# A change to a kernel

A Trainium2 kernel in raw Bass. Each change is traced through the code before it is run; then its result is given, and at the end why.

## The inputs

From the reference program:

~~~python
D_MODEL = 1024
BATCH = 1
SEQ = 2048
DEPTH = 1
N_MIXERS = 2
NORM_EPS = 1e-6
GLA_HEADS = 4
GLA_DK = D_MODEL // 2
GLA_DV = D_MODEL
GLA_DK_HEAD = GLA_DK // GLA_HEADS
GLA_DV_HEAD = GLA_DV // GLA_HEADS
GLA_RANK = 16
GLA_TAU = 16.0
GLA_CHUNK = 64
GLA_IN = 2 * GLA_DK + GLA_DV + GLA_RANK + GLA_DV
DSW_HEADS = 16
DSW_HEAD_DIM = D_MODEL // DSW_HEADS
DSW_WIDTH = DSW_HEADS * DSW_HEAD_DIM
DSW_GROUPS = ((128, 1), (512, 4), (2048, 16))
N_GROUPS = len(DSW_GROUPS)
DSW_IN = N_GROUPS * 3 * DSW_WIDTH + DSW_WIDTH
REL_BUCKETS = 32
REL_MAX_DIST = 2048
CTX_LEN = 256
GRID_W = 64
D_MIX = D_MODEL
D_ATTN = D_MIX // 2
D_CONV = D_MIX - D_ATTN
HEAD_DIM = 64
N_Q_HEADS = D_ATTN // HEAD_DIM
N_KV_HEADS = 2
GROUP = N_Q_HEADS // N_KV_HEADS
ROPE_AXIS_DIM = HEAD_DIM // 2
ROPE_THETA = 10000.0
Q_BLOCK = 128
CONV_WIDTH = 31
CONV_PAD = (CONV_WIDTH - 1) // 2
EPS = 1e-6
Q_LO, Q_HI = 0, D_ATTN
K_LO, K_HI = Q_HI, Q_HI + N_KV_HEADS * HEAD_DIM
D_IN = ZC_HI
def setup_inputs(seed=0):
    out = dict(first_inputs(seed))
    for name, value in second_inputs(seed + 1).items():
        if name != "x":
            out[name + "_2"] = value
    return out
def setup_inputs(seed=0):
    import zlib
    import numpy as np
    out = dict(_drawn_inputs(seed))
    spreads = {}
    factors = {'ctx_2': 8.0,
     'b_mod_2': 4.063,
     'norm_w_2': 3.521,
     'q_norm_w_2': 8.0,
     'k_norm_w_2': 8.0,
     'conv_b_2': 8.0,
     'conv_ln_w_2': 4.416,
     'conv_ln_b_2': 8.0,
     'b_pw_2': 8.0}
    for name, (base, spread) in spreads.items():
        noise = np.random.default_rng([zlib.crc32(name.encode()), seed]).standard_normal(out[name].shape)
        drawn = base * np.exp(spread * noise) if base else spread * noise
        out[name] = __import__('jax').numpy.asarray(drawn.astype(out[name].dtype))
    for name, factor in factors.items():
        out[name] = (out[name] * factor).astype(out[name].dtype)
    return out
~~~

## The kernel

This version passes the check below. Parts that the changes do not touch are left out, as marked.

~~~python
from contextlib import ExitStack
import numpy as np
import concourse.bass as bass
from concourse import mybir
F32 = mybir.dt.float32
F32R = mybir.dt.float32r
U32 = mybir.dt.uint32
ALU = mybir.AluOpType
ACT = mybir.ActivationFunctionType
AX_X = mybir.AxisListType.X
ds = bass.ds
P = 128
SEQ, D = 2048, 1024
KT = D // P
TB = 512
NB = SEQ // TB
NT = TB // P
EPS = 1e-6
UP = 1
# ... lines 20 to 36 left out
def pools(nc, ctx, phase):
    def sb(name, shape, dt=F32):
        return ctx.enter_context(nc.sbuf_tensor(f"{phase}_{name}", shape, dt))
    def ps(name, shape, dt=F32):
        return ctx.enter_context(nc.psum_tensor(f"{phase}_{name}", shape, dt))
    made = []
    starters = (nc.sync, nc.scalar, nc.vector, nc.gpsimd, nc.tensor)
    def sem(name):
        made.append(nc.alloc_semaphore(f"{phase}_{name}"))
# ... lines 46 to 49 left out
def modulation(nc, d, keep):
    with ExitStack() as ctx:
# ... lines 52 to 74 left out
        with nc.Block() as block:
            @block.sync
            def _(sp):
# ... lines 78 to 84 left out
            def _(act):
# ... lines 86 to 101 left out
            def _(pe):
# ... lines 103 to 124 left out
            def _(dve):
# ... lines 126 to 156 left out
def gla_block(nc, d, keep):
# ... lines 158 to 160 left out
    with ExitStack() as ctx:
# ... lines 162 to 231 left out
        with nc.Block() as block:
            @block.sync
            def _(sp):
# ... lines 235 to 244 left out
                with sp.Fori(0, NB) as b:
# ... lines 246 to 251 left out
                    with sp.Fori(0, 2) as g:
                        for s in range(4):
# ... lines 254 to 256 left out
                            if s == 1:
                                sp.wait_ge(y_done, UP + b * 8 + 8)
                                sp.dma_start(xtok[:, ds(g * 2, 2), :], x[:, ds(((b + 1) % NB) * NT + g * 2, 2), :]).then_inc(x_landed, 16)
# ... lines 260 to 263 left out
                sp.wait_ge(h1_stored, UP + 16 * NB)
                for s in range(4):
                    sp.wait_ge(w_landed[s], UP + 16 * (8 * NB + 1))
            @block.gpsimd
            def _(pool):
# ... lines 269 to 285 left out
                with pool.Fori(0, NB) as b:
# ... lines 287 to 302 left out
            def _(pe):
                def gemm(group, s, banks=G, first_wait=None, between=None):
                    pe.wait_ge(w_rest[s], UP + group + 1)
                    for k in range(KT):
                        if k == BETWEEN_AT and between is not None:
                            between()
                        if first_wait is not None:
# ... lines 310 to 375 left out
                with pe.Fori(0, NB) as b:
# ... lines 377 to 434 left out
            def _(act):
# ... lines 436 to 471 left out
                with act.Fori(0, NB) as b:
# ... lines 473 to 562 left out
            def _(dve):
# ... lines 564 to 605 left out
                with dve.Fori(0, NB) as b:
# ... lines 607 to 689 left out
                dve.wait_ge(h1, UP + 8 * NB)
# ... lines 691 to 693 left out
TAPS, PAD = 31, 15
LAG = 16
CONV_AT = TB + LAG
def context_keys(nc, d, keep):
    NC = CTX // P
    with ExitStack() as ctx:
# ... lines 700 to 709 left out
        kraw, ksq, kms, krs, kt = (sb(n, [P, CTX]) for n in ("kraw", "ksq", "kms", "krs", "kt"))
# ... lines 711 to 719 left out
        with nc.Block() as block:
            @block.sync
            def _(sp):
# ... lines 723 to 731 left out
            def _(act):
# ... lines 733 to 748 left out
                act.wait_ge(v_done, UP + 1)
                act.activation(vraw[:], BV[:, 0:CTX], ACT.Copy).then_inc(v_read, 1)
                act.wait_ge(kstep, UP + 1)
                act.activation(krs[:], kms[:], ACT.Ln).then_inc(ln, 1)
                act.wait_ge(ln, UP + 2)
                act.activation(krs[:], krs[:], ACT.Exp, scale=-0.5).then_inc(rs0, 1)
                act.wait_ge(vt, UP + 1)
                act.activation(vout[:], BT[:, 0:CTX].rearrange("p (t i) -> p t i", t=NC), ACT.Copy).then_inc(v_out, 1)
            @block.vector
            def _(dve):
                dve.wait_ge(sq, UP + NC)
                dve.tensor_scalar(st[:, 1, :], st[:, 0, :], 1.0 / D, EPS, ALU.mult, ALU.add).then_inc(ms, 1)
                dve.wait_ge(whi, UP + 1)
                dve.tensor_tensor(w_lo[:], w[:], w_hi[:].bitcast(F32), ALU.subtract).then_inc(wlo, 1)
                dve.wait_ge(rs0, UP + 1)
                newton_rsqrt(dve, st[:, 2, :], st[:, 1, :], st[:, 3, :], step, 0)
                dve.wait_ge(step, UP + 4)
                for t in range(NC):
                    dve.tensor_scalar(xc[:, t, :], xc[:, t, :], st[:, 2, t:t + 1], None, ALU.mult).then_inc(xn, 1)
                for c in range(KT):
                    dve.wait_ge(um, UP + c + 1)
                    dve.tensor_copy(u_hi[:, c, :], u[:, c, :]).then_inc(hi, 1)
                    dve.wait_ge(hi, UP + c + 1)
                    dve.tensor_tensor(u_lo[:, c, :], u[:, c, :], u_hi[:, c, :].bitcast(F32), ALU.subtract).then_inc(lo, 1)
                dve.wait_ge(ssum, UP + 1)
                dve.tensor_scalar(kms[:], BS[:, 0:CTX], 1.0 / HD, EPS, ALU.mult, ALU.add).then_inc(kstep, 1)
                dve.wait_ge(rs0, UP + 2)
                newton_rsqrt(dve, krs[:], kms[:], kt[:], step, 4)
                dve.wait_ge(step, UP + 8)
                dve.wait_ge(k_read, UP + 2)
                dve.scalar_tensor_tensor(kraw[:], kraw[:], cols[:, at_kw:at_kw + 1], krs[:], ALU.mult, ALU.mult).then_inc(k_out, 1)
            @block.tensor
            def _(pe):
                pe.wait_ge(xn, UP + NC)
                for c in range(KT):
                    if c >= 2:
                        pe.wait_ge(um, UP + c - 1)
                    for t in range(NC):
                        last = pe.transpose(XT[c % 2][:, P * t:P * (t + 1)], xc[:, t, P * c:P * (c + 1)], ident[:])
                    last.then_inc(xt, 1)
                pe.wait_ge(wlo, UP + 1)
                for bank, done, col0 in ((BK, k_done, 0), (BV, v_done, P)):
                    for k in range(KT):
                        pe.wait_ge(lo, UP + k + 1)
                        for n, (a, b) in enumerate(((w_hi, u_hi), (w_hi, u_lo), (w_lo, u_hi))):
                            last = pe.matmul(bank[:, 0:CTX], a[:, k, col0:col0 + P], b[:, k, :], start=(k == 0 and n == 0),
                                             stop=(k == KT - 1 and n == 2))
                    last.then_inc(done, 1)
                pe.wait_ge(ones_landed, UP + 16)
                pe.wait_ge(k_read, UP + 1)
                pe.matmul(BS[:, 0:CTX], head_ones[:], ksq[:], start=True, stop=True).then_inc(ssum, 1)
                pe.wait_ge(v_read, UP + 1)
                for t in range(NC):
                    last = pe.transpose(BT[:, P * t:P * (t + 1)], vraw[:, P * t:P * (t + 1)], ident[:])
                last.then_inc(vt, 1)
def projections(nc, d, keep):
    NW = 22
# ... lines 806 to 811 stand in the diff
        u_hi = [sb(f"u_hi{i}", [P, KT, TB], F32R) for i in range(2)]
        u_lo = [sb(f"u_lo{i}", [P, KT, TB], F32R) for i in range(2)]
        hbuf = sb("hbuf", [P, KT, TB])
        w_raw = [sb(f"w_raw{s}", [P, KT, P]) for s in range(4)]
        w_hi = [sb(f"w_hi{s}", [P, KT, P], F32R) for s in range(2)]
        w_lo = [sb(f"w_lo{s}", [P, KT, P], F32R) for s in range(2)]
        UB = 2 * LAG
        conv_in = sb("conv_in", [P, 4, UB + SEQ + PAD])
        CW = TB + LAG
        conv_acc = sb("conv_acc", [P, 4, CW])
        conv_w = sb("conv_w", [P, 4, TAPS])
        rot_t, head_ones, ones = sb("rot_t", [P, P]), sb("head_ones", [P, P]), sb("ones", [P, P])
        cos, sin = sb("cos", [P, TB]), sb("sin", [P, TB])
        ga, gt = sb("ga", [P, 2, TB]), sb("gt", [P, 2, TB])
        qraw = sb("qraw", [P, 6, TB])
        conv_rows = qraw[0:TAPS, 4, :]
        qsq = sb("qsq", [P, TB])
        qms, qrs, qt = sb("qms", [P, 2, TB]), sb("qrs", [P, 2, TB]), sb("qt", [P, TB])
        G = [ps(f"bank_g{i}", [P, TB]) for i in range(2)]
        BN, BS, BR, BV = (ps(n, [P, TB]) for n in ("bank_n", "bank_s", "bank_r", "bank_v"))
        consts, cleared, conv_w_turned, conv_w_done = (sem(n) for n in ("consts", "cleared", "conv_w_turned", "conv_w_done"))
        w_landed = [sem(f"w_landed{s}") for s in range(4)]
        w_rest = [sem(f"w_rest{s}") for s in range(4)]
        w_rounded, proj, evac = sem("w_rounded"), sem("proj"), sem("evac")
        h_landed, hsq, hadded, nsum, nms, nln, nrs0, nstep, hm, u_done_hi, u_done = (
            sem(n) for n in ("h_landed", "hsq", "hadded", "nsum", "nms", "nln", "nrs0", "nstep", "hm", "u_done_hi", "u_done"))
        glu, taps, conv_stored = sem("glu"), sem("taps"), sem("conv_stored")
        q_sq, q_sum, q_ms, q_ln, q_rs0, q_step, q_n, q_rot, q_sin, q_cos, q_done, q_stored, cs_landed = (
            sem(n) for n in ("q_sq", "q_sum", "q_ms", "q_ln", "q_rs0", "q_step", "q_n", "q_rot", "q_sin", "q_cos", "q_done", "q_stored", "cs_landed"))
        vt, v_out, v_stored, z_done = (sem(n) for n in ("vt", "v_out", "v_stored", "z_done"))
        z_stored = [sem(f"z_stored{i}") for i in range(2)]
        zout = sb("zout", [P, 2, TB])
        vraw = qraw[:, 5, :]
        vout = vraw.rearrange("p (t i) -> p t i", t=NT)
        hms, hrs, ht = sb("hms", [P, TB]), sb("hrs", [P, TB]), sb("ht", [P, TB])
        hsquare = (ht, hms)
        spare = sb("spare", [P, 1])
        qsin = sb("qsin", [P, 2, TB])
        zraw = sem("zraw")
        w_in = d["w_in_2"].rearrange("(k p) n -> p k n", p=P)
        h1t = d["h1t"].rearrange("(c p) t -> p c t", p=P)
        conv_y = d["conv_y"].rearrange("(c p) t -> p c t", p=P)
        vtok = d["vtok"].rearrange("(t p) n -> p t n", p=P)
        def add_h(eng, b, k):
            eng.wait_ge(hsq, UP + b * KT + k + 1)
            if k > 1:
                eng.wait_ge(hadded, UP + b * (KT - 1) + k - 1)
            eng.tensor_tensor(hrs[:], hsquare[0][:] if k == 1 else hrs[:], hsquare[k % 2][:], ALU.add).then_inc(hadded, 1)
        nc.all_engine_barrier()
        with nc.Block() as block:
            @block.sync
            def _(sp):
                for dst, src in ((rot_t, "rot_t"), (head_ones, "head_ones"), (ones, "ones"), (conv_rows, "conv_w_2")):
                    sp.dma_start(dst[:], d[src]).then_inc(consts, 16)
                sp.dma_start(hbuf[:], h1t[:, :, 0:TB]).then_inc(h_landed, 16)
                def load(it, n):
                    s, r = n % 4, n // 4
                    sp.wait_ge(w_rest[s], UP + it * 11 + r)
                    sp.dma_start(w_raw[s][:], w_in[:, :, COLS[n % NW]:COLS[n % NW] + P]).then_inc(w_landed[s], 16)
                for n in range(4):
                    load(0, n)
                sp.wait_ge(cleared, UP + 3)
                sp.wait_ge(u_done, UP + 8)
                sp.dma_start(hbuf[:], h1t[:, :, TB:2 * TB]).then_inc(h_landed, 16)
                with sp.Fori(0, NB // 2) as it:
                    for half in range(2):
                        b = it * 2 + half
                        sp.wait_ge(q_done, UP + b * 5)
                        for dst, src in ((cos, "cos"), (sin, "sin")):
                            sp.dma_start(dst[:], d[src][:, ds(b * TB, TB)]).then_inc(cs_landed, 16)
                        for j in range(NW):
                            load(it, half * NW + j + 4)
# ... lines 884 to 891 stand in the diff
                                sp.wait_ge(q_done, UP + b * 5 + i + 1)
                                dst = (d["qt"][P * i:P * (i + 1), ds(b * TB, TB)] if i < 4 else
                                       d["kt"][:, ds(b * TB + CTX, TB)])
                                sp.dma_start(dst, qraw[:, i, :]).then_inc(q_stored, 16)
                            if j == 18:
                                sp.wait_ge(v_out, UP + b + 1)
                                sp.dma_start(vtok[:, ds(b * NT + CTX // P, NT), :], vout).then_inc(v_stored, 16)
                            if j >= 16:
                                for i in ((j - 16,) if j < NW - 1 else (5, 6, 7)):
# ... lines 901 to 907 stand in the diff
                sp.wait_ge(v_stored, UP + 16 * NB)
                for i in range(2):
                    sp.wait_ge(z_stored[i], UP + 16 * 4 * NB)
                sp.wait_ge(h_landed, UP + 16 * (NB + 2))
                for s in range(4):
                    sp.wait_ge(w_landed[s], UP + 16 * (11 * NB // 2 + 1))
            @block.gpsimd
            def _(pool):
                pool.memset(conv_in[:], 0.0).then_inc(cleared, 2)
                pool.memset(conv_acc[:], 0.0).then_inc(cleared, 1)
                def rest(it, n):
                    s = n % 4
                    pool.wait_ge(w_rounded, UP + it * 44 + n + 1)
                    pool.tensor_tensor(w_lo[n % 2][:], w_raw[s][:], w_hi[n % 2][:].bitcast(F32), ALU.subtract).then_inc(w_rest[s], 1)
                rest(0, 0)
                with pool.Fori(0, NB // 2) as it:
                    for n in range(44):
                        rest(it, n + 1)
                        b, j = it * 2 + n // NW, n % NW
                        if 4 <= j < 4 + KT // 2:
                            if j == 4:
                                pool.wait_ge(u_done, UP + b * KT + KT)
                            for k in range(max(2 * (j - 4), 1), 2 * (j - 4) + 2):
                                add_h(pool, b + 1, k)
                        if 14 <= j < 19:
                            i = j - 14
                            pool.wait_ge(q_sin, UP + b * 5 + i + 1)
                            pool.wait_ge(q_cos, UP + b * 5 + i + 1)
                            pool.tensor_tensor(qraw[:, i, :], qraw[:, i, :], qsin[:, i % 2, :], ALU.add).then_inc(q_done, 1)
                        if 13 <= j < 18:
                            i = j - 13
                            if i == 0:
                                pool.wait_ge(cs_landed, UP + b * 32 + 32)
                            pool.wait_ge(q_rot, UP + b * 5 + i + 1)
                            pool.tensor_tensor(qraw[:, i, :], qraw[:, i, :], cos[:], ALU.mult).then_inc(q_cos, 1)
            @block.tensor
            def _(pe):
                pe.wait_ge(consts, UP + 64)
                for c in range(4):
                    last = pe.transpose(BS[:, TAPS * c:TAPS * (c + 1)], conv_rows[:, P * c:P * (c + 1)], ident[0:TAPS, 0:TAPS])
                last.then_inc(conv_w_turned, 1)
                def sum_h(b):
                    pe.wait_ge(nms, UP + b)
                    pe.wait_ge(hadded, UP + (b + 1) * (KT - 1))
                    pe.matmul(BN[:], ones[:], hrs[:], start=True, stop=True).then_inc(nsum, 1)
                sum_h(0)
                def turn(it, half, j):
                        b, n = it * 2 + half, half * NW + j
                        pe.wait_ge(w_rest[n % 4], UP + it * 11 + n // 4 + 1)
                        pe.wait_ge(evac, UP + b * NW + j)
                        for k in range(KT):
                            if j == 0:
                                pe.wait_ge(u_done, UP + b * 8 + k + 1)
                            for n, (w, a) in enumerate(((w_hi, u_hi), (w_hi, u_lo), (w_lo, u_hi))):
                                last = pe.matmul(G[j % 2][:], w[j % 2][:, k, :], a[half][:, k, :], start=(k == 0 and n == 0),
                                                 stop=(k == KT - 1 and n == 2))
                        last.then_inc(proj, 1)
# ... lines 965 to 981 left out
                with pe.Fori(0, NB // 2) as it:
# ... lines 983 to 986 left out
            def _(act):
# ... lines 988 to 1008 left out
                act.activation(conv_w[:].rearrange("p c k -> p (c k)"), BS[:, 0:NTAP], ACT.Copy, scale=0.5).then_inc(conv_w_done, 1)
                act.wait_ge(conv_w_done, UP + 1)
                act.activation(spare[:], conv_w[:, 0, 0:1], ACT.Copy).then_inc(evac, 1)
                with act.Fori(0, NB // 2) as it:
# ... lines 1013 to 1020 left out
                                act.activation(qrs[:, i % 2, :], qms[:, i % 2, :], ACT.Ln).then_inc(q_ln, 1)
                                act.wait_ge(q_ln, UP + b * 5 + j - 9)
                                act.activation(qrs[:, i % 2, :], qrs[:, i % 2, :], ACT.Exp, scale=-0.5).then_inc(q_rs0, 1)
                            if 4 <= j < 4 + KT // 2:
                                if j == 4:
                                    act.wait_ge(h_landed, UP + b * 16 + 32)
                                    act.wait_ge(nstep, UP + b * 4 + 4)
                                for k in range(2 * (j - 4), 2 * (j - 4) + 2):
                                    square_h(b + 1, k)
                            act.wait_ge(proj, UP + b * NW + j + 1)
                            if j < 8:
                                if j >= 4:
                                    act.wait_ge(glu, UP + b * 4 + j // 2 - 1)
                                else:
                                    act.wait_ge(z_done, UP + b * 8)
                                if j % 2 == 0:
                                    act.activation(ga[:, j // 2 % 2, :], G[0][:], ACT.Copy).then_inc(evac, 1)
                                else:
                                    act.activation(gt[:, j // 2 % 2, :], G[1][:], ACT.Tanh, scale=0.5).then_inc(evac, 1)
                            elif j < 13:
                                i = j - 8
                                if i == 0:
                                    act.wait_ge(q_sum, UP + b * 5)
                                    act.wait_ge(q_stored, UP + b * 80)
                                else:
                                    act.wait_ge(q_sum, UP + b * 5 + i)
                                act.activation(qsq[:], G[j % 2][:], ACT.Square).then_inc(q_sq, 1)
                                act.activation(qraw[:, i, :], G[j % 2][:], ACT.Copy).then_inc(evac, 1)
                            elif j == 13:
                                act.wait_ge(v_stored, UP + b * 16)
                                act.activation(vraw, G[j % 2][:], ACT.Copy).then_inc(evac, 1)
                            else:
                                i = j - 14
                                if i < 2:
                                    act.wait_ge(glu, UP + b * 4 + 4)
                                else:
                                    act.wait_ge(z_done, UP + b * 8 + i - 1)
                                act.activation(ga[:, i % 2, :], G[j % 2][:], ACT.Copy).then_inc(zraw, 1)
                                act.activation(gt[:, i % 2, :], G[j % 2][:], ACT.Tanh, scale=0.5).then_inc(evac, 1)
                            if j == 9:
                                rsqrt_h(b + 1)
                            if j == 16:
                                act.wait_ge(vt, UP + b + 1)
                                act.activation(vout, BV[:].rearrange("p (t i) -> p t i", t=NT), ACT.Copy).then_inc(v_out, 1)
            @block.vector
            def _(dve):
                def mean_h(b):
                    dve.wait_ge(nsum, UP + b + 1)
                    dve.tensor_scalar(hms[:], BN[:], 1.0 / D, EPS, ALU.mult, ALU.add).then_inc(nms, 1)
                def rs_h(b):
                    dve.wait_ge(nrs0, UP + b + 1)
                    newton_rsqrt(dve, hrs[:], hms[:], ht[:], nstep, b * 4)
                    dve.wait_ge(nstep, UP + b * 4 + 4)
                def modulate_h(b, half, k):
                    dve.scalar_tensor_tensor(hbuf[:, k, :], hbuf[:, k, :], gains[:, 1, k:k + 1], hrs[:], ALU.mult, ALU.mult).then_inc(hm, 1)
                    dve.wait_ge(hm, UP + b * 8 + k + 1)
                    dve.tensor_scalar(u_hi[half][:, k, :], hbuf[:, k, :], modv[:, 1, k:k + 1], None, ALU.add).then_inc(u_done_hi, 1)
# ... lines 1078 to 1093 stand in the diff
                mean_h(0)
                rs_h(0)
                for k in range(KT):
                    modulate_h(0, 0, k)
                dve.wait_ge(cleared, UP + 3)
                dve.wait_ge(conv_w_done, UP + 1)
# ... lines 1100 to 1108 stand in the diff
                            if 11 <= j < 16:
                                i = j - 11
                                dve.wait_ge(q_rs0, UP + b * 5 + i + 1)
                                newton_rsqrt(dve, qrs[:, i % 2, :], qms[:, i % 2, :], qt[:], q_step, b * 20 + i * 4)
                                dve.wait_ge(q_step, UP + b * 20 + i * 4 + 4)
                                at = at_qw if i < 4 else at_kw
                                dve.scalar_tensor_tensor(qraw[:, i, :], qraw[:, i, :], cols[:, at:at + 1], qrs[:, i % 2, :], ALU.mult, ALU.mult).then_inc(q_n, 1)
                            if 13 <= j < 18:
                                i = j - 13
                                if i == 0:
                                    dve.wait_ge(cs_landed, UP + b * 32 + 32)
                                dve.wait_ge(q_rot, UP + b * 5 + i + 1)
                                if i < 2:
                                    dve.wait_ge(q_done, UP + b * 5)
                                else:
                                    dve.wait_ge(q_done, UP + b * 5 + i - 1)
                                dve.tensor_tensor(qsin[:, i % 2, :], BR[:], sin[:], ALU.mult).then_inc(q_sin, 1)
                            if 9 <= j < 14:
                                dve.wait_ge(q_sum, UP + b * 5 + j - 8)
                                dve.tensor_scalar(qms[:, (j - 9) % 2, :], BS[:], 1.0 / HD, EPS, ALU.mult, ALU.add).then_inc(q_ms, 1)
                            if j == 9:
                                mean_h(b + 1)
                            if j == 11:
                                rs_h(b + 1)
                                dve.wait_ge(proj, UP + b * NW)
                            if 12 <= j < 12 + KT:
                                modulate_h(b + 1, 1 - half, j - 12)
                            if j >= 14:
                                i = j - 14
                                dve.wait_ge(zraw, UP + b * 8 + i + 1)
# ... lines 1139 to 1152 stand in the diff
    WEIGH_LAG, SPLIT_LAG = 5, 2
    GROUP_STEPS = (NQH // NKV) * NB
    STEPS = NKV * GROUP_STEPS
    PIECES = [(qt, n) for qt in range(NT) for n in range(-(-KEYS // TB))]
# ... lines 1157 to 1163 stand in the diff
        k_a = [sb(f"k_a{g}", [P, KEYS], F32R) for g in range(NKV)]
        k_b = [sb(f"k_b{g}", [HD + 1, KEYS], F32R) for g in range(NKV)]
        v_s = [sb(f"v_s{g}", [P, NKT, P], F32R) for g in range(NKV)]
        k_raw = sb("k_raw", [P, KEYS])
        v_raw = sb("v_raw", [P, NKT, HD])
        ones = sb("ones", [P, P])
        q_raw = [sb(f"q_raw{s}", [P, TB]) for s in range(2)]
        q_a = [sb(f"q_a{s}", [P, TB], F32R) for s in range(2)]
        q_b = [sb(f"q_b{s}", [HD + 1, TB], F32R) for s in range(2)]
        mx = sb("mx", [P, NT, 5])
        m = sb("m", [P, NT])
        mz = sb("mz", [P, NT, HD + 1])
        p_f = sb("p_f", [P, RING, TB])
        p_hi = sb("p_hi", [P, RING, TB], F32R)
        p_lo = sb("p_lo", [P, RING, TB], F32R)
        den = [sb(f"den{s}", [P, TB]) for s in range(2)]
        o_hi, o_out = sb("o_hi", [HD, TB]), sb("o_out", [HD, TB])
        recip = sb("recip", [P, NT])
        S = [ps(f"bank_s{i}", [P, TB]) for i in range(SBANKS)]
        M = [ps(f"bank_m{i}", [P, TB]) for i in range(MBANKS)]
        O = [ps(f"bank_o{i}", [P, TB]) for i in range(2)]
        B = ps("bank_b", [P, TB])
        (k_landed, v_landed, ones_landed, k_hi_done, k_lo_done, v_hi_done, v_lo_done, cleared, ones_row) = (
            sem(n) for n in ("k_landed", "v_landed", "ones_landed", "k_hi_done", "k_lo_done", "v_hi_done", "v_lo_done", "cleared", "ones_row"))
        loads_begun = sem("loads_begun")
        q_landed = [sem(f"q_landed{s}") for s in range(2)]
        q_hi_done, q_lo_done = sem("q_hi_done"), sem("q_lo_done")
        mx_done, mx_read, m_done, mz_done, row_done, row_read = (
            sem(n) for n in ("mx_done", "mx_read", "m_done", "mz_done", "row_done", "row_read"))
        s_done, p_done, hi_done, lo_done, den_done, pv_done = (
            sem(n) for n in ("s_done", "p_done", "hi_done", "lo_done", "den_done", "pv_done"))
        den_sum, o_hi_done, recip_done, r_row, o_sum, o_done, o_stored = (
            sem(n) for n in ("den_sum", "o_hi_done", "recip_done", "r_row", "o_sum", "o_done", "o_stored"))
        def need(eng, semaphore, n):
            if isinstance(n, int) and n <= 0:
                return
            eng.wait_ge(semaphore, UP + n)
        def steps(eng, body):
            last = GROUP_STEPS - 1
            for g in range(NKV):
                base = g * GROUP_STEPS
                body(base, 0, g, g - 1 if g else None, g)
                body(base + 1, 1, g, g, g)
                with eng.Fori(1, GROUP_STEPS // 2 - 1) as it:
                    for s in range(2):
                        body(it * 2 + (base + s), s, g, g, g)
                body(base + last - 1, 0, g, g, g)
                body(base + last, 1, g, g, g + 1 if g + 1 < NKV else None)
        nc.all_engine_barrier()
        with nc.Block() as block:
            @block.sync
            def _(sp):
                sp.dma_start(ones[:], d["ones"]).then_inc(ones_landed, 16)
                def load_q(i, s):
                    row, col = (i // NB) * HD, (i % NB) * TB
                    for half in range(2):
                        sp.dma_start(q_raw[s][HD * half:HD * (half + 1), :], d["qt"][ds(row, HD), ds(col, TB)]).then_inc(q_landed[s], 16)
# ... lines 1221 to 1231 left out
                def body(i, s, g, before, after):
# ... lines 1233 to 1238 left out
                    if before is not None:
                        sp.wait_ge(o_done, UP + i)
                        sp.dma_start(d["att"][ds(((i - 1) // NB) * HD, HD), ds(((i - 1) % NB) * TB, TB)], o_out[:]).then_inc(o_stored, 16)
                steps(sp, body)
                sp.wait_ge(o_done, UP + STEPS)
                sp.dma_start(d["att"][HD * (NQH - 1):HD * NQH, TB * (NB - 1):TB * NB], o_out[:]).then_inc(o_stored, 16)
                sp.wait_ge(o_stored, UP + 16 * STEPS)
            @block.gpsimd
            def _(pool):
                pool.memset(mz[:], 0.0).then_inc(cleared, 1)
                def body(i, s, g, before, after):
# ... lines 1250 to 1257 left out
            def _(pe):
                def piece(i, s, g, p):
# ... lines 1260 to 1264 left out
                    need(pe, mx_read, i * NP + max(p - MBANKS + 1, 0))
# ... lines 1266 to 1291 left out
                def body(i, s, g, before, after):
                    pe.wait_ge(row_read, UP + i + 1)
                    for kt in range(NKT):
# ... lines 1295 to 1300 left out
                        elif before is not None:
                            weigh(i - 1, 1 - s, before, NKT - WEIGH_LAG + kt)
                        if kt == 4 and before is not None:
                            sum_den(i - 1, 1 - s)
                        if kt == 6 and before is not None:
                            spread_reciprocal(i - 1)
                        if after is not None:
                            for p in TURN_PIECES[kt]:
# ... lines 1309 to 1314 left out
                for p in range(NP):
# ... lines 1316 to 1326 left out
            def _(act):
# ... lines 1328 to 1348 left out
                def body(i, s, g, before, after):
                    for kt in range(NKT):
# ... lines 1351 to 1357 left out
                        elif before is not None:
                            round_p(i - 1, NKT - 1)
                        if kt == 0 and after is not None:
                            round_q(i + 1, 1 - s)
                        if kt == 7 and before is not None:
                            finish(i - 1, 1 - s)
                        if kt == 16 and after is not None:
                            read_row(i + 1, 1 - s)
                round_q(0, 0)
                for g in range(NKV):
                    round_kv(g)
                read_row(0, 0)
                steps(act, body)
                round_p(STEPS - 1, NKT - 1)
                finish(STEPS - 1, 1)
            @block.vector
            def _(dve):
                def split_kv(g):
                    for t in range(NKT):
                        last = dve.tensor_copy(k_b[g][HD:HD + 1, P * t:P * (t + 1)], ones[HD:HD + 1, :])
                    last.then_inc(ones_row, 1)
                    dve.wait_ge(k_hi_done, UP + g + 1)
                    dve.tensor_tensor(k_b[g][0:HD, :], k_raw[0:HD, :], k_a[g][0:HD, :].bitcast(F32), ALU.subtract).then_inc(k_lo_done, 1)
                    dve.wait_ge(v_hi_done, UP + g + 1)
                    dve.tensor_tensor(v_s[g][:, :, HD:P], v_raw[:], v_s[g][:, :, 0:HD].bitcast(F32), ALU.subtract).then_inc(v_lo_done, 1)
                def split_q(i, s):
                    dve.wait_ge(q_hi_done, UP + 2 * i + 2)
                    dve.tensor_tensor(q_a[s][HD:P, :], q_raw[s][HD:P, :], q_a[s][HD:P, :].bitcast(F32), ALU.subtract).then_inc(q_lo_done, 1)
                def reduce(i, p):
                    qt, n = PIECES[p]
                    dve.wait_ge(mx_done, UP + i * NP + p + 1)
                    if p == 0:
                        need(dve, m_done, i)
                    dve.reduce_max(mx[:, qt, n:n + 1], M[p % MBANKS][:, 0:min(TB, KEYS - TB * n)], AX_X).then_inc(mx_read, 1)
                def column(i):
                    dve.wait_ge(mx_read, UP + (i + 1) * NP)
                    need(dve, mz_done, i)
                    dve.reduce_max(m[:], mx[:], AX_X).then_inc(m_done, 1)
                    dve.wait_ge(m_done, UP + i + 1)
                    dve.wait_ge(cleared, UP + 1)
                    need(dve, row_done, i)
                    dve.tensor_scalar(mz[:, :, HD], m[:], -1.0, None, ALU.mult).then_inc(mz_done, 1)
                def split_p(i, kt):
                    dve.wait_ge(hi_done, UP + i * NKT + kt + 1)
                    need(dve, pv_done, i * NKT + kt - RING + 1)
                    dve.tensor_tensor(p_lo[:, kt % RING, :], p_f[:, kt % RING, :], p_hi[:, kt % RING, :].bitcast(F32), ALU.subtract).then_inc(lo_done, 1)
                def finish(i, s):
                    dve.wait_ge(o_hi_done, UP + i + 1)
                    dve.tensor_tensor(o_hi[:], O[s][0:HD, :], o_hi[:], ALU.add).then_inc(o_sum, 1)
                    dve.wait_ge(r_row, UP + i + 1)
                    dve.wait_ge(o_sum, UP + i + 1)
                    need(dve, o_stored, 16 * i)
                    dve.tensor_tensor(o_out[:], o_hi[:], B[0:HD, :], ALU.mult).then_inc(o_done, 1)
                def invert(i):
                    dve.wait_ge(den_sum, UP + i + 1)
                    need(dve, r_row, i)
                    dve.reciprocal(recip[:], B[:, 0:NT]).then_inc(recip_done, 1)
                def body(i, s, g, before, after):
                    for kt in range(NKT):
                        if kt >= SPLIT_LAG:
                            split_p(i, kt - SPLIT_LAG)
                        elif before is not None:
                            split_p(i - 1, NKT - SPLIT_LAG + kt)
                        if kt == 0 and after is not None:
                            split_q(i + 1, 1 - s)
# ... lines 1423 to 1433 stand in the diff
                split_q(0, 0)
                for p in range(NP):
                    reduce(0, p)
                    if p in KV_SPLIT_AT:
                        split_kv(KV_SPLIT_AT.index(p))
                column(0)
                steps(dve, body)
                for kt in range(NKT - SPLIT_LAG, NKT):
                    split_p(STEPS - 1, kt)
                invert(STEPS - 1)
                finish(STEPS - 1, 1)
def output(nc, d, keep):
    NC = 4
    TILES = NC + KT
    with ExitStack() as ctx:
        sb, ps, sem = pools(nc, ctx, "out")
        cols, modv, ident = keep["cols"], keep["modv"], keep["ident"]
        def col(name, j):
            at = VROWS[name][0] + j
            return cols[:, at:at + 1]
        wo_hi, wo_lo = sb("wo_hi", [P, KT, D], F32R), sb("wo_lo", [P, KT, D], F32R)
        wp_hi, wp_lo = sb("wp_hi", [P, NC, TB], F32R), sb("wp_lo", [P, NC, TB], F32R)
        y = sb("y", [P, NC, TB])
        at = sb("at", [P, NC, TB])
        z = sb("z", [P, KT, TB])
        h1 = sb("h1", [P, KT, TB])
        c_hi, c_lo = sb("c_hi", [P, NC, TB], F32R), sb("c_lo", [P, NC, TB], F32R)
        f_hi, f_lo = sb("f_hi", [P, KT, TB], F32R), sb("f_lo", [P, KT, TB], F32R)
        sq = sb("sq", [P, TB])
        acc = sb("acc", [P, TB])
        th = sb("th", [P, TB])
        rs = sb("rs", [P, TB])
        ob = sb("ob", [P, 2, NT, P])
        ones = sb("ones", [P, P])
        half_lnb = sb("half_lnb", [P, NC])
        w_raw = [h1[:].rearrange("p a b -> p (a b)")[:, D * i:D * (i + 1)] for i in range(4)]
        G = [ps(f"bank_g{i}", [P, TB]) for i in range(2)]
        T = [ps(f"bank_t{i}", [P, TB]) for i in range(2)]
        BM, BV = ps("bank_m", [P, TB]), ps("bank_v", [P, TB])
        w_landed = [sem(f"w_landed{i}") for i in range(4)]
        loads_begun = sem("loads_begun")
        ones_landed, w_hi_done, w_lo_done, lnb_done = (sem(n) for n in ("ones_landed", "w_hi_done", "w_lo_done", "lnb_done"))
        y_landed, at_landed, za_landed, zc_landed, h1_landed = (
            sem(n) for n in ("y_landed", "at_landed", "za_landed", "zc_landed", "h1_landed"))
        biased, mean_sum, centred, squared, var_sum, var_done, ln_done, rs0_done, rs_step, normed, tanh_done, shifted, swished, c_hi_done, c_lo_done = (
            sem(n) for n in ("biased", "mean_sum", "centred", "squared", "var_sum", "var_done", "ln_done", "rs0_done", "rs_step",
                             "normed", "tanh_done", "shifted", "swished", "c_hi_done", "c_lo_done"))
        prod, gated, f_hi_done, f_lo_done, x_out, turned, t_read = (
            sem(n) for n in ("prod", "gated", "f_hi_done", "f_lo_done", "x_out", "turned", "t_read"))
        stored = [sem(f"stored{i}") for i in range(2)]
        wp_lo_done, gate_halved, y_added, sq_added = (sem(n) for n in ("wp_lo_done", "gate_halved", "y_added", "sq_added"))
        half_gate = sb("half_gate", [P, KT])
        NWT = KT + 2
        def tiles(name):
            return d[name].rearrange("(c p) t -> p c t", p=P)
        nc.all_engine_barrier()
        with nc.Block() as block:
            @block.sync
            def _(sp):
# ... lines 1493 to 1512 left out
                with sp.Fori(0, NB) as b:
                    nxt = sp.snap((b + 1) % NB)
# ... lines 1515 to 1530 left out
                for i in range(2):
                    sp.wait_ge(stored[i], UP + 16 * 4 * NB)
                for s in (y_landed, at_landed, za_landed, zc_landed, h1_landed):
                    sp.wait_ge(s, UP + 16 * (NB + 1))
            @block.gpsimd
            def _(pool):
# ... lines 1537 to 1540 left out
            def _(pe):
                def sums(b, bank, ready, src, done):
                    pe.wait_ge(ready, UP + (b + 1) * (NC - 1))
                    pe.matmul(bank[:], ones[:], src, start=True, stop=True).then_inc(done, 1)
# ... lines 1545 to 1570 left out
                with pe.Fori(0, NB) as b:
# ... lines 1572 to 1585 left out
            def _(act):
# ... lines 1587 to 1636 left out
                with act.Fori(0, NB) as b:
# ... lines 1638 to 1655 left out
            def _(dve):
# ... lines 1657 to 1712 left out
                with dve.Fori(0, NB) as b:
# ... lines 1714 to 1793 left out
~~~

## The check

Each version is built for the chip and then run in the instruction-level simulator with its race detector on. The run must end, and the outputs must be finite and agree with the reference within bounds. A version can fail by a data race, a semaphore race, a deadlock, NaN or inf, wrong values, a read of memory that it has not written, or a refusal by the build. The simulator fills memory that was never written with NaN and refuses most reads of bytes that still belong to an earlier tile.

## Change 1, to the kernel above

~~~diff
--- before.py
+++ after.py
@@ -806,6 +806,9 @@
     COLS = ([c for i in range(4) for c in (COL_A + P * i, COL_G + P * i)] + [COL_Q + P * i for i in range(4)] + [COL_K, COL_V]
             + [COL_ZA + P * i for i in range(4)] + [COL_ZC + P * i for i in range(4)])
     NTAP = 4 * TAPS
+    TAPS_OF_TURN = [10, 10, 8] + [0] * 2 + [8] * 5 + [2] * 6 + [8] * 4 + [6] * 2
+    CARRIED = sum(TAPS_OF_TURN[:4])
+    assert sum(TAPS_OF_TURN) == NTAP and sum(TAPS_OF_TURN[4:8]) <= NTAP // 2
     with ExitStack() as ctx:
         sb, ps, sem = pools(nc, ctx, "proj")
         cols, modv, gains, ident = keep["cols"], keep["modv"], keep["gains"], keep["ident"]
@@ -884,8 +887,8 @@
                             if j == 20:
                                 sp.wait_ge(u_done, UP + b * 8 + 16)
                                 sp.dma_start(hbuf[:], h1t[:, :, ds(((b + 2) % NB) * TB, TB)]).then_inc(h_landed, 16)
-                            if j == 2:
-                                sp.wait_ge(taps, UP + b * NTAP)
+                            if j == 3:
+                                sp.wait_ge(taps, UP + b * NTAP + CARRIED)
                                 sp.dma_start(conv_y[:, :, ds(b * TB, CW)], conv_acc[:]).then_inc(conv_stored, 16)
                             if 16 <= j < 21:
                                 i = j - 16
@@ -901,7 +904,7 @@
                                     sp.wait_ge(z_done, UP + b * 8 + i + 1)
                                     dst = d["za" if i < 4 else "zc"][P * (i % 4):P * (i % 4 + 1), ds(b * TB, TB)]
                                     sp.dma_start(dst, zout[:, i % 2, :]).then_inc(z_stored[i % 2], 16)
-                sp.wait_ge(taps, UP + NB * NTAP)
+                sp.wait_ge(taps, UP + NB * NTAP + CARRIED)
                 sp.dma_start(conv_y[:, :, NB * TB:NB * TB + CW], conv_acc[:]).then_inc(conv_stored, 16)
                 sp.wait_ge(conv_stored, UP + 16 * (NB + 1))
                 sp.wait_ge(q_stored, UP + 16 * 5 * NB)
@@ -1078,16 +1081,17 @@
                     dve.wait_ge(u_done_hi, UP + b * 8 + k + 1)
                     dve.scalar_tensor_tensor(u_lo[half][:, k, :], hbuf[:, k, :], modv[:, 1, k:k + 1], u_hi[half][:, k, :].bitcast(F32),
                                              ALU.add, ALU.subtract).then_inc(u_done, 1)
-                def tap(b, m):
+                def tap(b, m, before):
                     k, c = m % (2 * TAPS) // 2, m // (2 * TAPS) * 2 + m % 2
                     src = conv_in[:, c, ds(b * TB + (UB - LAG - PAD + k), CW)]
                     if k == 0:
                         dve.tensor_scalar(conv_acc[:, c, :], src, conv_w[:, c, 0:1], None, ALU.mult).then_inc(taps, 1)
                     else:
-                        dve.wait_ge(taps, UP + b * NTAP + m - 1)
+                        dve.wait_ge(taps, UP + before)
                         dve.scalar_tensor_tensor(conv_acc[:, c, :], src, conv_w[:, c, k:k + 1], conv_acc[:, c, :], ALU.mult, ALU.add).then_inc(taps, 1)
-                TAPS_OF_TURN = [0] * 4 + [10] * 4 + [8] * 2 + [4] * 6 + [8] * 4 + [6] * 2
-                assert sum(TAPS_OF_TURN) == NTAP and sum(TAPS_OF_TURN[:8]) <= 2 * TAPS
+                def carried_taps(b, former, first, count):
+                    for i in range(first, first + count):
+                        tap(former, NTAP - CARRIED + i, b * NTAP + max(i - 1, 0))
                 at_qw, at_kw = VROWS["q_norm_w_2"][0], VROWS["k_norm_w_2"][0]
                 for k in range(1, KT):
                     add_h(dve, 0, k)
@@ -1100,9 +1104,11 @@
                 with dve.Fori(0, NB // 2) as it:
                     for half in range(2):
                         b = it * 2 + half
-                        m = 0
+                        former = dve.snap((b + (NB - 1)) % NB)
                         for j in range(NW):
                             if j < 8 and j % 2:
+                                if j == 5:
+                                    dve.wait_ge(taps, UP + b * NTAP + CARRIED)
                                 dve.wait_ge(evac, UP + b * NW + j + 2)
                                 dve.scalar_tensor_tensor(conv_in[:, j // 2, ds(b * TB + UB, TB)], gt[:, j // 2 % 2, :], 1.0, ga[:, j // 2 % 2, :],
                                                          ALU.add, ALU.mult).then_inc(glu, 1)
@@ -1139,14 +1145,18 @@
                                 dve.wait_ge(evac, UP + b * NW + j + 2)
                                 dve.wait_ge(z_stored[i % 2], UP + b * 64 + 16 * (i // 2))
                                 dve.scalar_tensor_tensor(zout[:, i % 2, :], gt[:, i % 2, :], 1.0, ga[:, i % 2, :], ALU.add, ALU.mult).then_inc(z_done, 1)
-                            if j == 4:
+                            if j == 5:
                                 dve.wait_ge(glu, UP + b * 4 + 2)
                                 dve.wait_ge(conv_stored, UP + b * 16 + 16)
                             if j == 8:
                                 dve.wait_ge(glu, UP + b * 4 + 4)
-                            for _ in range(TAPS_OF_TURN[j]):
-                                tap(b, m)
-                                m += 1
+                            done = sum(TAPS_OF_TURN[:j])
+                            if done < CARRIED:
+                                carried_taps(b, former, done, TAPS_OF_TURN[j])
+                            else:
+                                for m in range(done - CARRIED, done - CARRIED + TAPS_OF_TURN[j]):
+                                    tap(b, m, b * NTAP + CARRIED + m - 1)
+                carried_taps(NB, NB - 1, 0, CARRIED)
 def attention(nc, d, keep):
     NKT = KEYS // P
     RING, SBANKS, MBANKS = 6, 2, 3
@@ -1157,7 +1167,7 @@
     NP = len(PIECES)
     TURN_PIECES = [[] for _ in range(NKT)]
     for p in range(NP):
-        TURN_PIECES[2 + p * 13 // NP].append(p)
+        TURN_PIECES[2 + p * 12 // NP].append(p)
     with ExitStack() as ctx:
         sb, ps, sem = pools(nc, ctx, "att")
         ident = keep["ident"]
@@ -1423,11 +1433,11 @@
                         if after is not None:
                             for p in TURN_PIECES[kt]:
                                 reduce(i + 1, p)
-                            if kt == 15:
+                            if kt == 14:
                                 column(i + 1)
                         if kt == 4 and before is not None:
                             invert(i - 1)
-                        if kt == 10 and before is not None:
+                        if kt == 8 and before is not None:
                             finish(i - 1, 1 - s)
                 KV_SPLIT_AT = [4 + 8 * g for g in range(NKV)]
                 dve.wait_ge(ones_landed, UP + 16)
~~~

### Trace

**1. The hunks.**
- Hunk 1 moves `TAPS_OF_TURN` up, changes it, and adds `CARRIED` and an assert.
- Hunk 2 (sync): the `conv_y` store moves from `j == 2` to `j == 3`, with its `taps` wait raised by `CARRIED`.
- Hunk 3: the final `conv_y` store waits `NB * NTAP + CARRIED`.
- Hunk 4: `tap` takes an explicit wait value, and `carried_taps` is new.
- Hunk 5: `former` is snapped on the Vector queue, and a `taps` wait precedes the GLU write at `j == 5`.
- Hunk 6: the `conv_stored` wait moves to `j == 5`, the tap issue is rewritten, and a tail of 28 taps follows the loop.
- Hunks 7 and 8 (attention): pieces spread over 12 turns, `column` at 14, `finish` at 8.

**2. Table arithmetic.** 10+10+8 = 28, then 0+0, 5·8 = 40, 6·2 = 12, 4·8 = 32, 2·6 = 12. The sum is 124 = `4 * TAPS`, over 3+2+5+6+4+2 = 22 entries = `NW`. `CARRIED = sum([:4])` = 28. `sum([4:8])` = 0+8+8+8 = 24 ≤ 62. Both asserts hold.

**3. Which taps run where?** At j=0, `done`=0 gives carried i 0..9; at j=1, 10..19; at j=2, `done`=20 gives 20..27. At j=3 and 4, `done`=28 is not below 28 and the range is empty. At j=5, m runs 0..7. The last turn, j=21, starts at `done`=118, so m = 90..95. Carried i maps to m = 96+i, so 96..123 complete the set. Each tap of a block runs exactly once.

**4. Channels of the carried taps.** For m ≥ 62, c = 2 + m%2. For m=96, k = 34//2 = 17; for m=123, k = 61//2 = 30. So the carried taps touch only channels 2 and 3 and never k=0; the overwriting form is never carried.

**5. Counter values.** Each body of b adds 28+96 = 124, so b starts at b·124, and after the loop the count is 496, then 524 with the tail. The final store waits for 496+28 = 524, which matches.

Does each accumulate wait for the tap two before it, on the same channel? For own tap m, the tap m-2 brings the count to b·124+28+m-1, exactly the value passed. For carried i ≥ 2, tap i-2 gives b·124+i-1, again the value passed. For i=0 the predecessor is m=94 of the previous block, finished at b·124-1; the wait is b·124. For i=1 it is m=95, finished at b·124; the wait is b·124+0. All read-after-write pairs on `conv_acc` are covered, which matters because the Trainium skill's VectorE page says the DRAIN does not make a same-engine read after write safe.

**6. First trip, b=0.** `former` = (0+3)%4 = 3. The carried taps read `conv_in` channels 2, 3 near column 1536+1+k. Written by whom? `pool.memset(conv_in[:], 0.0)` and `pool.memset(conv_acc[:], 0.0)`, with `dve.wait_ge(cleared, UP + 3)` before the loop. So they compute 0·w+0 = 0. The store at b=0 writes zeros to columns 0..527, as before, and the next store replaces 512..527. Nothing unwritten is read.

**7. Bounds.** The source starts at former·512+32-16-15+k and runs 528. At former=3, k=30 it ends at 1536+1+30+528 = 2095. The width is 32+2048+15 = 2095, so it fits exactly. The tail passes the Python ints NB and NB-1; `ds` with ints is already used in attention, where `steps` passes an int `base`. The modulo snap has a counterpart in `sp.snap((b + 1) % NB)`. Its range is 0..3.

**8. Does a GLU write disturb carried reads?** Block b writes columns b·512+32 onward. Carried taps of b-1 read to b·512+47, so they overlap on a shared channel. GLU at j=1 writes channel 0 and at j=3 channel 1, neither carried. GLU at j=5 writes channel 2, behind `dve.wait_ge(taps, UP + b * NTAP + CARRIED)`, and j=7 writes channel 3 later on the same queue. The earlier readers of channels 0 and 1 are m ≤ 61 of b-1; by carried i=0 the queue has waited for b·124, so they are complete. Values also stay the same: the overlapping columns are still zero for channels 2 and 3, and feed only x ≥ 513, which the next block's store overwrites.

**9. Do own taps see GLU data?** m=0..23 at j=5..7 use channels 0 and 1, behind `glu` b·4+2. Within j=5 the GLU write comes first and then that wait; these taps read only channels 0 and 1, so the third increment is not needed. From j=8, `glu` b·4+4 is waited; m reaches 62 only later (28+62 = 90 lies in turn 17, where the table reaches 84..92). Safe.

**10. Store against overwrite.** Sync waits `taps` ≥ b·124+28 and then reads `conv_acc`. The next tap is m=0 at j=5, after `conv_stored` b·16+16. For b=3 that is 64, the fourth store. The tail of 28 taps runs after that, and the fifth store waits 524. Could the two DRAM stores, overlapping by 16 columns, be in flight together? Store b+1 needs taps issued after `conv_stored` of store b was waited, so they cannot. The count 28 cannot be reached by later taps early either, since m=0 is gated by the store.

**11. Deadlock in projections?** Sync at j=3 has already issued `load` for n up to half·22+7. It then needs turn 2 of the Vector queue, which needs `evac` of turn 1. The ScalarE turn needs `z_done` b·8, from the previous block, and weight tiles whose loads were issued. The z stores of the previous block were issued at j=16..21 before sync came here. At turn 5 the Vector queue needs sync's j=3 store; sync's load of n=7 waits for the low part of n=3, produced by GpSimd without turn 5. No cycle appears in the printed lines; some PE and ScalarE lines are left out.

**12. Attention pieces.** NP = 4·5 = 20 and NKT = 2304/128 = 18. p=0 goes to turn 2; p=10 to 2+6 = 8; p=19 to 2+228//20 = 13. At most two land in a turn, under the three M banks. PE and Vector queues share `TURN_PIECES`, and a piece waits `mx_read` of p-3, reduced in an earlier or the same turn. `column` at 14 comes after piece 19 at 13, and `column` also waits `mx_read` (i+1)·20. Its `mz` overwrite still waits `row_done`. The PE turn that moves the row is left out; ScalarE reads it at 16, and an earlier `mz_done` only helps.

**13. `finish` at 8.** It waits `o_hi_done` (ScalarE turn 7) and `r_row` (PE turn 6, after `invert` at Vector turn 4). ScalarE turn 7 needs PE's score 7; PE's weigh of 2 at turn 7 needs the split made at Vector turn 4. PE piece 9 at turn 7 needs piece 6, reduced at turn 5. None needs Vector turn 8 or later. `o_stored` 16·(i-1) belongs to the store issued in sync's former body; the q-load lines around it are left out. The reads of `B` and `O[s]` keep their semaphore waits, so an earlier turn changes no ordering.

**14. Weighing.** Every counter, bound and hazard checked closes. The riskiest new access is the carried taps' read of `conv_in` channels 2 and 3 beside the next block's GLU write; it is closed by the `taps` wait at `j == 5`, and the accumulator side by `conv_stored` b·16+16. The remaining risk lies in left-out PE, ScalarE and sync lines in attention. The forecast is a pass.

Verdict before the run: it passes the check (chance of passing: 90 in 100).

### Result

The version passed the check.

## Why change 1 passed

A near version failed with a data race:

~~~text
RaceCondition: Single-core race (core 0)
WRITE(proj_conv_in) without proper synchronization with prior op READ(proj_conv_in) which is DVE instruction #1123, but this WRITE is only synchronized with DVE instructions through #1122.
[cut]
~~~

From that version to this one:

~~~diff
--- before.py
+++ after.py
@@ -807,5 +807,5 @@
             + [COL_ZA + P * i for i in range(4)] + [COL_ZC + P * i for i in range(4)])
     NTAP = 4 * TAPS
-    TAPS_OF_TURN = [8, 8, 4] + [0] * 2 + [8] * 3 + [7] * 2 + [4] * 6 + [7] * 6
+    TAPS_OF_TURN = [10, 10, 8] + [0] * 2 + [8] * 5 + [2] * 6 + [8] * 4 + [6] * 2
     CARRIED = sum(TAPS_OF_TURN[:4])
     assert sum(TAPS_OF_TURN) == NTAP and sum(TAPS_OF_TURN[4:8]) <= NTAP // 2
@@ -1108,4 +1108,6 @@
                         for j in range(NW):
                             if j < 8 and j % 2:
+                                if j == 5:
+                                    dve.wait_ge(taps, UP + b * NTAP + CARRIED)
                                 dve.wait_ge(evac, UP + b * NW + j + 2)
                                 dve.scalar_tensor_tensor(conv_in[:, j // 2, ds(b * TB + UB, TB)], gt[:, j // 2 % 2, :], 1.0, ga[:, j // 2 % 2, :],
@@ -1166,5 +1168,5 @@
     TURN_PIECES = [[] for _ in range(NKT)]
     for p in range(NP):
-        TURN_PIECES[2 + p * 13 // NP].append(p)
+        TURN_PIECES[2 + p * 12 // NP].append(p)
     with ExitStack() as ctx:
         sb, ps, sem = pools(nc, ctx, "att")
@@ -1432,9 +1434,9 @@
                             for p in TURN_PIECES[kt]:
                                 reduce(i + 1, p)
-                            if kt == 15:
+                            if kt == 14:
                                 column(i + 1)
                         if kt == 4 and before is not None:
                             invert(i - 1)
-                        if kt == 10 and before is not None:
+                        if kt == 8 and before is not None:
                             finish(i - 1, 1 - s)
                 KV_SPLIT_AT = [4 + 8 * g for g in range(NKV)]
~~~

The easiest place to break is the GLU write at `j == 5`, which fills channel 2 of `conv_in` from column `b * TB + UB`, that is b·512+32. The carried taps of the former block read channels 2 and 3 of the same buffer, the last ones up to b·512+47 exclusive.

Inside `carried_taps` each tap waits for `b * NTAP + max(i - 1, 0)`, which confirms only the tap two before it. After the 28 carried taps the last wait therefore covers i ≤ 25, and i = 26 (channel 2) and i = 27 (channel 3) are still unconfirmed. `dve.wait_ge(taps, UP + b * NTAP + CARRIED)` needs b·124+28 and so confirms both before the write.

The near version had `CARRIED` = 20 and no such wait. Its last carried tap confirmed i ≤ 17, leaving i = 18, on channel 2, open. The message fits: the write is synchronised through #1122 and the read is #1123. That #1123 is tap i = 18 is likely, as the message prints no tap number. The rule, that a later write on the Vector queue must be synchronized with the earlier reader of the same bytes, comes from the message. The added wait is the line that bears on it; the new table changes how many taps are carried (28 for 20) and how the block's own taps spread over the turns, and by the counts above it would still leave the last two carried taps open.

On a chip. No chip run of this version is shown, and a pass in the simulator leaves that open.

The trace in hindsight. Step 8 decided it: it names the column overlap and the `j == 5` wait on `taps`. Step 5 supplies the counts behind that wait, recounted as right, though it does not spell out that i = 26 and 27 stay open without the wait.

Step 9 is false in one place: "where the table reaches 84..92". The running sum is 88 before turn 17 and 96 after it. Position 90 does lie in turn 17, so the conclusion that m = 62 comes after the `glu` wait stands.

Steps 11 to 13 lean partly on left-out PE, ScalarE and sync lines. The pass settles, for the simulator, that neither the projections nor the earlier attention turns deadlock or race. The same taps without the wait and with this table are not run.

To carry over. When accumulation steps are carried past a block boundary, compare the last value their own waits confirm with the number issued, and find the wait or explicit drain that covers the rest before the next write to the bytes they read.
